# A change to a kernel

A Trainium2 kernel in raw Bass. Each change is traced through the code before it is run; then its result is given, and at the end why.

## The inputs

From the reference program:

~~~python
D_MODEL = 2048
BATCH = 1
SEQ = 256
DEPTH = 1
EPS = 1e-6
NEG_INF = -1e30
FORCE = 1e9
ROPE_THETA = 500000.0
Q_BLOCK = 128
MLA_HEADS = 16
MLA_NOPE = 128
MLA_ROPE = 64
MLA_QK = MLA_NOPE + MLA_ROPE
MLA_V = 128
MLA_Q_RANK = 512
MLA_KV_RANK = 512
NSA_HEADS = 16
NSA_GROUPS = 4
NSA_HPG = NSA_HEADS // NSA_GROUPS
NSA_DK = 192
NSA_DV = 128
NSA_ROPE = NSA_DK // 4
CMP_LEN = 32
CMP_STRIDE = 16
CMP_HIDDEN_K = 4 * NSA_DK
CMP_HIDDEN_V = 4 * NSA_DV
SLC_LEN = 64
SLC_TOPK = 16
WINDOW = 512
SLC_Q_CHUNK = 32
N_BRANCHES = 2
D_FF = -(-8 * D_MODEL // (3 * 256)) * 256
IN_SIZES = (
    MLA_Q_RANK, MLA_KV_RANK, MLA_ROPE,
    NSA_HEADS * NSA_DK,
    NSA_GROUPS * NSA_DK, NSA_GROUPS * NSA_DV,
    NSA_GROUPS * NSA_DK, NSA_GROUPS * NSA_DV,
    NSA_GROUPS * NSA_DK, NSA_GROUPS * NSA_DV,
    NSA_HEADS * 3,
    N_BRANCHES * D_MODEL,
)
D_IN = sum(IN_SIZES)
kernel_name = "hybrid_mla_nsa_gated_swiglu"
~~~

The reference program's inputs, by name, type and shape:

~~~text
x: float32 [1, 256, 2048]
attn_norm_g: float32 [1, 2048]
w_in: float32 [1, 2048, 12144]
mla_q_lat_g: float32 [1, 512]
mla_kv_lat_g: float32 [1, 512]
mla_w_uq: float32 [1, 512, 3072]
mla_w_uk: float32 [1, 512, 2048]
mla_w_uv: float32 [1, 512, 2048]
mla_q_norm_g: float32 [1, 192]
mla_k_norm_g: float32 [1, 192]
nsa_q_norm_g: float32 [1, 192]
nsa_k_norm_g: float32 [1, 3, 192]
cmp_pe_k: float32 [1, 32, 192]
cmp_pe_v: float32 [1, 32, 128]
cmp_k_w1: float32 [1, 6144, 768]
cmp_k_b1: float32 [1, 768]
cmp_k_w2: float32 [1, 768, 192]
cmp_k_b2: float32 [1, 192]
cmp_v_w1: float32 [1, 4096, 512]
cmp_v_b1: float32 [1, 512]
cmp_v_w2: float32 [1, 512, 128]
cmp_v_b2: float32 [1, 128]
w_proj_mla: float32 [1, 2048, 2048]
w_proj_nsa: float32 [1, 2048, 2048]
w_out: float32 [1, 2048, 2048]
ffn_norm_g: float32 [1, 2048]
w_ffn_gate: float32 [1, 2048, 5632]
w_ffn_up: float32 [1, 2048, 5632]
w_ffn_down: float32 [1, 5632, 2048]
~~~

## The kernel

This version passes the check below. Parts that the changes do not touch are left out, as marked.

~~~python
from contextlib import ExitStack, nullcontext
import concourse.bass as bass
from concourse import mybir
F32 = mybir.dt.float32
F32R = mybir.dt.float32r
BF16 = mybir.dt.bfloat16
ALU = mybir.AluOpType
ACT = mybir.ActivationFunctionType
AXX = mybir.AxisListType.X
P = 128
D = 2048
SEQ = 256
TT = SEQ // P
KD = D // P
EPS = 1e-6
HEADS, GROUPS = 16, 4
HPG = HEADS // GROUPS
DK, DV = 192, 128
RANK = 512
MLA_NOPE, MLA_ROT, NSA_ROT = 128, 64, 48
# ... lines 21 to 26 stand in the diff
KF = D_FF // P
N = 512
NT = D // N
FT = D_FF // N
SCALE = DK ** -0.5
# ... lines 32 to 34 left out
O_Q = O_KR + MLA_ROT
O_KC = O_Q + HEADS * DK
O_VC = O_KC + GROUPS * DK
O_KS = O_VC + GROUPS * DV
O_VS = O_KS + GROUPS * DK
O_KW = O_VS + GROUPS * DV
O_VW = O_KW + GROUPS * DK
# ... lines 42 to 51 stand in the diff
                 first=False, last=False, off=None, w=None, c0=None, c1=None, h=None):
        self.kind, self.kinds, self.bank, self.which, self.tile, self.pair = kind, kinds, bank, which, tile, pair
        self.slot, self.job, self.lo, self.hi, self.h = slot, job, lo, hi, h
        self.weight, self.col, self.lhs, self.chunk, self.m, self.width, self.rows = weight, col, lhs, chunk, m, width, rows
        self.step, self.start, self.first, self.last = step, start, first, last
        self.off, self.w, self.c0, self.c1 = off, w, c0, c1
        self.base, self.per, self.ahead = {}, {}, None
# ... lines 59 to 61 left out
def transfers(u):
    return 1 if u.lhs == "fk" else 2
def number(phases):
    seen = {}
    for ph in phases:
# ... lines 67 to 74 left out
        per = {k: local[k] - seen.get(k, 0) for k in local}
# ... lines 76 to 85 left out
def count(s, i, kind, more=0):
    n, per = s.base.get(kind, 0) + more, s.per.get(kind, 0)
    return i * per + n if per else n
# ... lines 89 to 92 left out
def tile_units(out, weight, col, lhs, chunks, width, per_unit, rows=P, k0=0, **about):
    steps = []
    for c in range(0, chunks, per_unit):
        m = min(per_unit, chunks - c)
        steps.append(Step("unit", ("unit",), bank=out, weight=weight, col=col, lhs=lhs, chunk=k0 + c, m=m,
                          width=width, rows=rows, first=c == 0, last=c + m == chunks, **about))
    return steps
def weave(units, extras):
    steps = []
    for k, u in enumerate(units):
        steps.append(u)
        steps += extras.get(k, [])
    for k in sorted(extras):
        if k >= len(units):
            steps += extras[k]
    return steps
def done(bank, what, taken=False, **about):
    return Step("done_" + what, ("tile" + bank,) + ("taken",) * taken, bank=bank, **about)
# ... lines 111 to 116 left out
def turn_heads(which, a, b, before=0):
# ... lines 118 to 134 left out
def merge_extras(*many):
    out = {}
    for e in many:
        for k, v in e.items():
            out.setdefault(k, []).extend(v)
    return out
# ... lines 141 to 185 stand in the diff
    u += tile_units("B", "mla_w_uq", 0, "cq", 4, 2 * DK, 2, step=4 * DK)
    u += tile_units("A", "mla_w_uq", 2 * DK, "cq", 4, 2 * DK, 2, step=4 * DK)
    u += tile_units("B", "mla_w_uv", 0, "ckv", 4, N, 2, step=N)
    u += tile_units("A", "w_in", O_GM, "x", KD, N, 2, step=N)
    ex = {1: [done("A", "mla_k", taken=True), k_sq("mla")],
# ... lines 191 to 197 left out
    u = tile_units("A", "ks_kw", 0, "x", KD, 2 * DK, 2, step=DK)
    u += tile_units("B", "vs_vw", 0, "x", KD, 2 * DV, 4, step=DV)
    u += tile_units("A", "w_in", O_Q, "x", KD, 2 * DK, 2, step=4 * DK)
    u += tile_units("B", "w_in", O_Q + 2 * DK, "x", KD, 2 * DK, 2, step=4 * DK)
    u += tile_units("A", "w_proj_mla", 0, "om", KD, N, 2, step=N)
    ex = {7: [done("A", "nsa_k", taken=True), k_sq("nsa")],
# ... lines 204 to 212 left out
    def merged(back):
        u = tile_units("A", "w_in", O_GM + D, "x", KD, N, 2, step=N, start=0 if not back else N)
        u += tile_units("B", "w_proj_nsa", 0, "on", KD, N, 2, step=N, start=0 if not back else N)
        ex = {7: [done("A", "gate_n")], 15: [Step("done_y_n", ("tileB", "merged"), bank="B", tile=back)]}
# ... lines 217 to 223 left out
    for n in range(NT):
        bank = "AB"[n % 2]
        what, t = ("turn_h", n - 1) if n else ("turn_merged", NT - 1)
        ex = {k + 1: [Step(what, ("fill", "sfill"), pair=k, tile=t)] for k in range(2)}
        g += weave(tile_units(bank, "w_out", n * N, "m", KD, N, 2), ex) + [done(bank, "h", tile=n)]
    phases.append(Phase(g))
    def ffn(back):
        u = tile_units("A", "w_ffn_gate", 0, "x", KD, N, 2, step=N, start=N if back else 0)
        u += tile_units("B", "w_ffn_up", 0, "x", KD, N, 2, step=N, start=N if back else 0)
        ex = {7: [Step("done_ff_gate", ("tileA", "ff"), bank="A")], 15: [done("B", "ff_up")]}
# ... lines 234 to 243 left out
    for n in range(NT):
        bank = "AB"[n % 2]
        u = tile_units(bank, "w_ffn_down", n * N, "ff", KF, N, 2)
        ex = {2: [Step("turn_ff", ("fill", "sfill"), pair=0, tile=FT - 1)], 3: [Step("turn_ff", ("fill", "sfill"), pair=1, tile=FT - 1)]} if n == 0 else {}
# ... lines 248 to 250 left out
def build(nc, A, out):
    PH = schedule()
    with ExitStack() as ctx:
        def sem(name):
            return ctx.enter_context(nc.semaphore(name))
        base = [nc.sbuf_base]
        def at(name, shape, dt, off):
            off = (off + 31) // 32 * 32
# ... lines 259 to 274 left out
        ident = sb("ident", [P, P])
# ... lines 276 to 292 left out
        FIXED = base[0]
        KB = 1024
        def over(name, shape, dt, kb):
            return at(name, shape, dt, FIXED + int(kb * KB))
# ... lines 297 to 323 stand in the diff
        qkT_m = over("qkT_m", [HALF, 8, 2 * SEQ], F32, 76)
        v_m = over("v_m", [P, TT, HPG, DV], F32, 92)
        on = [over(f"on_{p}", [P, HEADS, SEQ], F32R, 64 + 16 * k) for k, p in enumerate(("hi", "lo"))]
        qkT_n = over("qkT_n", [HALF, 6, 2 * SEQ], F32, 0)
        v_n = over("v_n", [P, TT, 2, DV], F32, 12)
# ... lines 329 to 335 left out
        ps = [ctx.enter_context(nc.psum_tensor(f"ps{b}", [P, 512], F32)) for b in range(8)]
        BANK = {"A": (ps[0], ps[1]), "B": (ps[2], ps[3])}
        S, TP, OP, QT = ps[4], ps[5], ps[6], ps[7]
        rx, hrx, msx = small[:, 0:2], small[:, 2:4], small[:, 4:6]
        ms, rs = small[:, 8:24], small[:, 24:40]
# ... lines 341 to 351 left out
        const = sem("const")
        const0 = sem("const0")
        bias_in = sem("bias_in")
        x_in = [sem(f"x_in{q}") for q in range(NT)]
# ... lines 356 to 358 left out
        hi_made, split, used = sem("hi_made"), sem("split"), sem("used")
        free = {"A": sem("freeA"), "B": sem("freeB")}
        filled, fill_hi, fill_out = sem("filled"), sem("fill_hi"), sem("fill_out")
# ... lines 362 to 365 left out
        flat_made, flat_hi, flat_out = sem("flat_made"), sem("flat_hi"), sem("flat_out")
        scored, negmax, exped, probs = sem("scored"), sem("negmax"), sem("exped"), sem("probs_ready")
        turned, pt_out, valued, o_hi, o_free = sem("turned"), sem("pt_out"), sem("valued"), sem("o_hi"), sem("o_free")
        act_tmp, dve_tmp = {}, {}
        acted = {k: sem("acted_" + k) for k in ("hidden_k", "hidden_v", "gate_m", "gate_n", "ff", "krg")}
        made = {k: sem("made_" + k) for k in ("hidden_k", "hidden_v", "cmp_k", "cmp_v", "merged", "h", "ff", "gates", "arg_k", "arg_v", "shared_key")}
# ... lines 372 to 385 left out
        def pieces(u, i, k):
            r0, r1 = u.chunk * u.rows, (u.chunk + u.m) * u.rows
            step = u.step
            dst = raw[0:u.rows, k, 0:u.m * u.width].rearrange("p (c n) -> p c n", c=u.m)
            def src(name, col, width):
# ... lines 391 to 412 left out
        def halves(u):
            b = BANK[u.bank]
            if u.lhs == "fk":
                return [(0, 0, 512, b[0]), (0, 512, HID_K, b[1])]
            if u.lhs in ("fv", "hk", "hv"):
                return [(0, 0, u.width, b[0])]
            return [(t, 0, u.width, b[t]) for t in range(TT)]
# ... lines 420 to 426 stand in the diff
            (cos_n[:], A["cos_n"].rearrange("(t p) c -> p t c", p=P)), (sin_n[:], A["sin_n"].rearrange("(t p) c -> p t c", p=P)),
            (cos_c[:], A["cos_c"]), (sin_c[:], A["sin_c"]),
            (g_head[:, 0, :], A["mla_q_norm_g"].partition_broadcast(P)), (g_head[:, 1, :], A["mla_k_norm_g"].partition_broadcast(P)),
            (g_head[:, 2, :], A["nsa_q_norm_g"].partition_broadcast(P)),
# ... lines 431 to 437 left out
        def _(sp):
            for u, i in walk(sp, PH):
                if u.kind != "unit":
                    continue
# ... lines 442 to 454 stand in the diff
            us = [s for s in ph.steps if s.kind == "unit"]
            nxt = []
            for q in PH[n + 1:]:
                nxt += [s for s in q.steps if s.kind == "unit"]
# ... lines 459 to 472 left out
        def split_hi(act, s, i, more, rows, n, loads):
            k = slot_of(s, more)
            per = s.per.get(f"load{k}", 0)
            act.wait_ge(loaded[k], i * (16 * per) + 16 * loads if per else 16 * loads)
            wait(act, used, count(s, i, "unit", more + 1 - RING))
            nc.scalar.activation(whi[0:rows, k, 0:n], raw[0:rows, k, 0:n], ACT.Copy).then_inc(hi_made, 1)
        def split_lo(dve, s, i, more, rows, n, loads):
            k = slot_of(s, more)
            wait(dve, hi_made, count(s, i, "unit", more + 1))
            nc.vector.tensor_tensor(wlo[0:rows, k, 0:n], raw[0:rows, k, 0:n], whi[0:rows, k, 0:n].bitcast(F32),
                                    ALU.subtract).then_inc(split, 1)
        FB = [QT, TP, S, OP]
        PAIRED = ("turn_merged", "turn_h", "turn_ff")
# ... lines 486 to 494 stand in the diff
            return s.job if s.which == "mla" else s.job // 2
        def branches(s):
            b = [(0, P, 0), (P, 3 * P, 1)]
            return b + [(3 * P, 3 * P + CROWS, s.job % 2)] if s.which == "nsa" else b
# ... lines 499 to 503 left out
        def _(act):
            for dst, src in consts[:NFIRST]:
                act.dma_start(dst, src).then_inc(const0, 16)
            def copy(dst, src, **kw):
                return nc.scalar.activation(dst, src, ACT.Copy, **kw)
            def turn_split(s, i, src, hi, gain=None):
                wait(act, filled, count(s, i, "fill", 1))
                for c in range(src.shape[1]):
                    kw = {"scale": gain[:, c:c + 1]} if gain is not None else {}
                    ins = copy(hi[:, c, :], src[:, c, :], **kw)
                ins.then_inc(fill_hi, 1)
            first = True
            for s, i in walk(act, PH):
                k = s.kind
# ... lines 518 to 538 stand in the diff
                    act.wait_ge(half_rstd, 1)
                    for t in range(TT):
                        copy(kr[:, t, :], BANK[s.bank][t][:, 0:MLA_ROT], scale=rx[:, t:t + 1])
                        ins = nc.scalar.activation(gsig[:, t * 48:t * 48 + 48], BANK[s.bank][t][:, MLA_ROT:MLA_ROT + 48],
                                                   ACT.Tanh, scale=hrx[:, t:t + 1])
                    ins.then_inc(free[s.bank], 1)
                elif k == "done_lat":
                    act.wait_ge(used, count(s, i, "unit"))
                    for t in range(TT):
                        ins = copy(lat[:, t, s.which, :], BANK[s.bank][t][:, :], scale=rx[:, t:t + 1])
# ... lines 549 to 561 stand in the diff
                    act.wait_ge(made["arg_" + s.which], 1)
                    a = hid_a[:, hidden_cols(s.which)]
                    nc.scalar.activation(a, a, ACT.Tanh, scale=0.7978845608028654).then_inc(acted["hidden_" + s.which], 1)
                elif k == "turn_hidden":
                    wait(act, filled, count(s, i, "fill", 1))
                    n = s.c1 - s.c0
                    copy(hT[0][:, s.c0:s.c1, :], QT[:, 0:n * CROWS].rearrange("p (c n) -> p c n", c=n)).then_inc(fill_hi, 1)
                elif k == "turn_cmp":
                    wait(act, filled, count(s, i, "fill", 1))
                    copy(kcT[:], QT[0:HALF, 0:2 * CROWS].rearrange("p (c n) -> p c n", c=2)).then_inc(fill_out, 1)
                elif k == "done_mla_k":
                    act.wait_ge(used, count(s, i, "unit"))
# ... lines 574 to 576 left out
                elif k == "done_mla_q":
                    act.wait_ge(used, count(s, i, "unit"))
# ... lines 579 to 581 left out
                elif k in ("k_sq", "q_sq"):
                    n, w = (HPG, MLA_NOPE) if s.which == "mla" and k == "k_sq" else (2, DK)
                    nc.scalar.drain()
                    for t in range(TT):
                        for q in range(n):
                            m = ms[:, t * n + q:t * n + q + 1] if k == "k_sq" else ms_q[:, 2 * (s.h + q) + t:2 * (s.h + q) + t + 1]
                            ins = nc.scalar.activation(squares[:, t * n + q, 0:w], BANK[s.bank][t][:, q * w:(q + 1) * w], ACT.Square,
                                                       scale=DK ** -0.5 if s.which == "mla" else norm_x[:, t:t + 1], accum_out=m)
                    ins.then_inc(free[s.bank], 1)
                elif k == "done_mla_v":
                    act.wait_ge(used, count(s, i, "unit"))
                    for t in range(TT):
                        ins = copy(v_m[:, t, :, :], BANK[s.bank][t][:, :].rearrange("p (h n) -> p h n", h=HPG))
                    ins.then_inc(free[s.bank], 1)
                elif k in ("done_nsa_k", "done_nsa_q"):
                    act.wait_ge(used, count(s, i, "unit"))
                    h0 = 4 if k == "done_nsa_k" else s.h
                    for t in range(TT):
                        ins = copy(qk_n[:, t, h0:h0 + 2, :], BANK[s.bank][t][:, 0:2 * DK].rearrange("p (h n) -> p h n", h=2),
                                   scale=rx[:, t:t + 1])
                    ins.then_inc(taken, 1)
                elif k == "done_nsa_v":
                    act.wait_ge(used, count(s, i, "unit"))
                    for t in range(TT):
                        ins = copy(v_n[:, t, :, :], BANK[s.bank][t][:, 0:2 * DV].rearrange("p (h n) -> p h n", h=2),
                                   scale=rx[:, t:t + 1])
                    ins.then_inc(free[s.bank], 1)
                elif k == "done_gate_m":
                    act.wait_ge(used, count(s, i, "unit"))
                    for t in range(TT):
                        ins = nc.scalar.activation(M[:, t, bass.ds(i * N, N)], BANK[s.bank][t][:, :], ACT.Tanh, scale=hrx[:, t:t + 1])
                    ins.then_inc(free[s.bank], 1)
                elif k == "done_gate_n":
                    act.wait_ge(used, count(s, i, "unit"))
                    for t in range(TT):
                        ins = nc.scalar.activation(mt[:, t, :], BANK[s.bank][t][:, :], ACT.Tanh, scale=hrx[:, t:t + 1])
                    ins.then_inc(free[s.bank], 1)
                elif k == "turn_heads":
                    act.wait_ge(filled, count(s, i, "fill", 1))
                    copy(head_view(s.which)[1][:, s.lo, :], QT[0:HALF, :]).then_inc(fill_out, 1)
# ... lines 622 to 630 left out
                elif k == "turn_probs":
                    act.wait_ge(turned, count(s, i, "turn_probs", 1))
                    if s.which == "mla":
                        copy(pT[:, 0:3 * P], TP[:, 0:3 * P]).then_inc(pt_out, 1)
                    else:
                        copy(pT[:, 0:3 * P], TP[:, 0:3 * P])
                        copy(pT[0:CROWS, 3 * P:4 * P], TP[0:CROWS, 3 * P:4 * P]).then_inc(pt_out, 1)
                elif k == "values":
                    if s.last:
# ... lines 640 to 642 left out
                        copy(o[:, bass.ds(i * HPG + r, 1), :].rearrange("p a n -> p (a n)"), OP[:, 0:SEQ]).then_inc(o_hi, 1)
                elif k == "turn_merged":
                    hi = mT[0]
# ... lines 646 to 653 left out
                elif k == "done_ff_gate":
                    act.wait_ge(h_rstd, 1)
                    act.wait_ge(used, count(s, i, "unit"))
                    act.wait_ge(filled, count(s, i, "fill"))
                    for t in range(TT):
# ... lines 659 to 665 stand in the diff
                elif k == "load_x":
                    act.wait_ge(valued, count(s, i, "values"))
                    act.dma_start(h[:], A["x"].rearrange("(t p) n -> p t n", p=P)).then_inc(xt_in, 16)
                elif k == "done_down":
                    act.wait_ge(free[s.bank], count(s, i, "tile" + s.bank, 1))
                    cols = slice(s.tile * N, (s.tile + 1) * N)
                    act.dma_start(out.rearrange("(t p) n -> p t n", p=P)[:, :, cols], h[:, :, cols]).then_inc(stored, 16)
            act.wait_ge(stored, 16 * NT)
        @block.vector
        def _(dve):
            def fence():
                nc.vector.drain()
            def turn_split(s, i, src, hi, lo, gain=None):
                wait(dve, fill_hi, count(s, i, "sfill", 1))
# ... lines 680 to 685 left out
                ins.then_inc(fill_out, 1)
# ... lines 687 to 689 left out
            nc.vector.memset(ms_kr, 0.0).then_inc(o_free, 1)
            fence()
            first = True
            for s, i in walk(dve, PH):
                k = s.kind
# ... lines 695 to 711 stand in the diff
                    c0 = 2 * s.pair
                    turn_split(s, i, f, xT_hi[:, c0:c0 + 2, :], xT_lo[:, c0:c0 + 2, :], gcols[:, c0:c0 + 2])
                elif k == "x_squares":
                    dve.wait_ge(x_in[s.tile], 16)
                    q = s.tile
                    for t in range(TT):
                        square_sum(x_sb[:, t, q * N:(q + 1) * N], hss[:, t * NT + q:t * NT + q + 1], rot[:].rearrange("p a n -> p (a n)"))
                elif k == "x_ms":
# ... lines 720 to 726 stand in the diff
                elif k == "done_krg":
                    dve.wait_ge(free[s.bank], count(s, i, "tile" + s.bank, 1))
                    nc.vector.tensor_scalar(gsig, gsig, 0.5, 0.5, ALU.mult, ALU.add)
                    fence()
                    gv = gsig.rearrange("p (t h b) -> p t h b", t=TT, b=3)
                    for j in range(2):
                        for t in range(TT):
                            nc.vector.tensor_copy(gates[:, :, j, t:t + 1], gv[:, t, :, 1 + j:2 + j])
                        nc.vector.tensor_copy(gates[:, :, j, 2:3], gv[:, j, :, 0:1])
# ... lines 736 to 761 stand in the diff
                elif k == "lat_b":
                    dve.wait_ge(rstd_ready, count(s, i, "ms"))
                    for t in range(TT):
                        ins = nc.vector.scalar_tensor_tensor(out=lat[:, t, s.which, :], in0=lat[:, t, s.which, :], scalar=rs[:, t:t + 1],
                                                             in1=g_lat[:, s.which, :], op0=ALU.mult, op1=ALU.mult)
# ... lines 767 to 770 left out
                elif k in ("done_hidden_k", "done_hidden_v"):
# ... lines 772 to 774 left out
                    dve.wait_ge(used, count(s, i, "unit"))
# ... lines 776 to 779 left out
                    ins.then_inc(free[s.bank], 1)
# ... lines 781 to 793 left out
                elif k == "turn_hidden":
                    n = s.c1 - s.c0
                    wait(dve, fill_hi, count(s, i, "sfill", 1))
                    nc.vector.tensor_tensor(hT[1][:, s.c0:s.c1, :], QT[:, 0:n * CROWS].rearrange("p (c n) -> p c n", c=n),
                                            hT[0][:, s.c0:s.c1, :].bitcast(F32), ALU.subtract).then_inc(fill_out, 1)
                elif k == "done_cmp_k":
                    dve.wait_ge(used, count(s, i, "unit"))
                    nc.vector.tensor_tensor(kc[:], BANK[s.bank][0][0:CROWS, 0:DK], b2[:, 0:DK], ALU.add).then_inc(free[s.bank], 1)
                    fence()
                    square_sum(kc[:], ms[0:CROWS, 8:9], junk[0:CROWS].rearrange("p a n -> p (a n)")[:, 0:DK])
                    nc.vector.tensor_scalar(ms[0:CROWS, 8:9], ms[0:CROWS, 8:9], 1.0 / DK, EPS, ALU.mult, ALU.add).then_inc(made["cmp_k"], 1)
                elif k == "done_cmp_v":
                    dve.wait_ge(used, count(s, i, "unit"))
                    nc.vector.tensor_tensor(v_c[:], BANK[s.bank][0][0:CROWS, 0:DV], b2[:, DK:], ALU.add).then_inc(free[s.bank], 1)
# ... lines 808 to 821 left out
                elif k == "gains":
                    dve.wait_ge(const, 16 * (NCONST - NFIRST))
# ... lines 824 to 837 left out
                    dve.wait_ge(free["B"], count(s, i, "tileB"))
# ... lines 839 to 850 left out
                    nc.vector.tensor_tensor(x2, q4[2], q4[3], ALU.add).then_inc(made["shared_key"], 1)
# ... lines 852 to 891 left out
                elif k == "values":
                    if s.last:
# ... lines 894 to 896 left out
                        hi, lo = (o[q][:, bass.ds(i * HPG + r, 1), :].rearrange("p a n -> p (a n)") for q in range(2))
# ... lines 898 to 949 left out
                        ins = nc.vector.scalar_tensor_tensor(out=ft[:, t, :], in0=ft[:, t, :], scalar=1.0, in1=BANK["A"][t][:, :],
                                                             op0=ALU.add, op1=ALU.mult)
# ... lines 952 to 956 left out
                        ins = nc.vector.scalar_tensor_tensor(out=ft[:, t, :], in0=ft[:, t, :], scalar=hs2[:, t:t + 1], in1=BANK["B"][t][:, :],
                                                             op0=ALU.mult, op1=ALU.mult)
# ... lines 959 to 969 left out
        def _(pool):
# ... lines 971 to 988 left out
            rsqrt(rx, msx, TT).then_inc(x_rstd, 1)
            pool.wait_ge(const, 16 * (NCONST - NFIRST))
            for s, i in walk(pool, PH):
                k = s.kind
                if k == "lat_a":
                    pool.wait_ge(ms_ready, count(s, i, "ms", 1))
                    rsqrt(rs[:, 0:TT], ms[:, 0:TT], TT).then_inc(rstd_ready, 1)
                elif k == "done_cmp_k":
                    pool.wait_ge(made["cmp_k"], 1)
                    rsqrt(rs[0:CROWS, 8:9], ms[0:CROWS, 8:9], 1, CROWS).then_inc(cmp_rstd, 1)
# ... lines 999 to 1001 left out
                elif k == "shared_key":
                    pool.wait_ge(made["shared_key"], 1)
                elif k == "k_sq":
                    n = HPG if s.which == "mla" else 2
                    m = ms[:, 0:TT * n]
                    pool.wait_ge(free["A"], count(s, i, "tileA"))
# ... lines 1008 to 1013 left out
                    rsqrt(rs[:, 0:TT * n], ms[:, 0:TT * n], TT * n).then_inc(rstd_ready, 1)
# ... lines 1015 to 1021 left out
                elif k == "k_scale" and s.which == "nsa":
                    pool.wait_ge(scaled, count(s, i, "scale", 1))
                    rotate(qk_n, 4, 0, NSA_ROT // 2, (cos_n[:], sin_n[:], cos_n[:], sin_n[:]))
                elif k == "q_sq":
# ... lines 1026 to 1029 left out
                    pool.wait_ge(free[s.bank], count(s, i, "tile" + s.bank))
# ... lines 1031 to 1039 left out
        def _(pe):
            def turn(dst, src, rows=P):
                return nc.tensor.transpose(dst, src, ident[0:rows, 0:rows])
            def turn_pair(src, cols, bank):
                for c in range(2):
                    for t in range(TT):
                        ins = turn(bank[:, c * SEQ + t * P:c * SEQ + (t + 1) * P], src[:, t, cols + c * P:cols + (c + 1) * P])
                return ins
            for s, i in walk(pe, PH):
                k = s.kind
                if k in PAIRED:
                    pe.wait_ge(fill_out, count(s, i, "fill", -1))
                elif "fill" in s.kinds and k not in ("setup", "turn_x"):
                    pe.wait_ge(fill_out, count(s, i, "fill"))
                if k == "unit":
                    if s.first:
                        wait(pe, free[s.bank], count(s, i, "tile" + s.bank))
                        if s.pair is not None:
                            pe.wait_ge(fill_out, 2 + s.pair)
# ... lines 1059 to 1065 stand in the diff
                            wait(pe, fill_out, 1 + KD // 2)
                    elif s.pair is not None:
                        pe.wait_ge(fill_out, 2 + s.pair)
                    elif s.lhs in ("ff", "m") or s.weight == "w_ffn_gate":
                        if s.chunk >= (KF if s.lhs == "ff" else KD) - 4:
                            wait(pe, fill_out, count(s, i, "fill"))
                    pe.wait_ge(split, count(s, i, "unit", 1))
                    sl = slot_of(s)
                    outs = halves(s)
                    M_ = CROWS if s.lhs in ("fk", "fv", "hk", "hv") else P
                    for c in range(s.m):
                        first, last = s.first and c == 0, s.last and c == s.m - 1
                        for t, c0, c1, bank in outs:
                            dst = bank[0:M_, 0:c1 - c0]
# ... lines 1080 to 1082 left out
                            nc.tensor.matmul(dst, lhsT(s, 0, s.chunk + c, t), wl, start=False, stop=False)
                            ins = nc.tensor.matmul(dst, lhsT(s, 1, s.chunk + c, t), wh, start=False, stop=last)
                    ins.then_inc(used, 1)
                elif k == "setup":
                    pe.wait_ge(const0, 16 * NFIRST)
# ... lines 1088 to 1095 stand in the diff
                    pe.wait_ge(fill_out, max(1, count(s, i, "fill") - 3))
                    turn_pair(x_sb, 2 * s.pair * P, FB[s.bank]).then_inc(filled, 1)
# ... lines 1098 to 1111 stand in the diff
                elif k == "turn_hidden":
                    pe.wait_ge(made["hidden_" + ("k" if s.c0 < 6 else "v")], 1)
                    for c in range(s.c0, s.c1):
                        ins = turn(QT[:, (c - s.c0) * CROWS:(c - s.c0 + 1) * CROWS], hid[:, c * P:(c + 1) * P], CROWS)
                    ins.then_inc(filled, 1)
                elif k == "turn_cmp":
# ... lines 1118 to 1120 left out
                    ins.then_inc(filled, 1)
                elif k == "turn_heads":
                    X = head_view(s.which)[0]
                    pe.wait_ge(roped, count(s, i, "rope"))
                    pe.wait_ge(scaled, count(s, i, "scale"))
                    if s.job:
                        pe.wait_ge(pt_out, count(s, i, "turn_probs"))
                    for slot, bank in ((s.lo, QT), (s.hi, TP)):
# ... lines 1129 to 1131 left out
                        ins.then_inc(filled, 1)
                elif k == "scores":
                    T = head_view(s.which)[1]
                    r, kk = (s.job, HPG + s.job) if s.which == "mla" else (s.job // 2, HPG + s.job % 2)
                    pe.wait_ge(fill_out, count(s, i, "fill", -s.lo))
# ... lines 1137 to 1152 left out
                elif k == "turn_probs":
                    Pb = Pbs[:, s.job % 2, :]
                    pe.wait_ge(probs, count(s, i, "turn_probs", 1))
                    pe.wait_ge(fill_out, count(s, i, "fill"))
# ... lines 1157 to 1160 left out
                    ins.then_inc(turned, 1)
# ... lines 1162 to 1177 left out
                elif k == "turn_merged":
                    pe.wait_ge(made["merged"], count(s, i, "merged"))
                    turn_pair(mt, 2 * s.pair * P, FB[s.pair]).then_inc(filled, 1)
                elif k == "turn_h":
                    pe.wait_ge(free["AB"[s.tile % 2]], count(s, i, "tile" + "AB"[s.tile % 2]))
                    turn_pair(h, s.tile * N + 2 * s.pair * P, FB[s.pair]).then_inc(filled, 1)
                elif k == "turn_ff":
                    pe.wait_ge(free["B"], count(s, i, "tileB"))
# ... lines 1186 to 1227 left out
~~~

## The check

Each version is built for the chip and then run in the instruction-level simulator with its race detector on. The run must end, and the outputs must be finite and agree with the reference within bounds. A version can fail by a data race, a semaphore race, a deadlock, NaN or inf, wrong values, a read of memory that it has not written, or a refusal by the build. The simulator fills memory that was never written with NaN and refuses most reads of bytes that still belong to an earlier tile. The race detector takes semaphore waits and drains, with what follows from them, as order. Queue order serves between TensorE's matmuls and transposes, except in the row-tile case below; on another engine it does not order a compute instruction's write after an earlier compute instruction's read, whatever the distance. It also counts as data races, when nothing orders them, two engines on one PSUM bank and 32-partition quadrant, reads included; two matmuls from different row tiles of one tiling mode into one bank and quadrant; and two Pool instructions in which different Q7 cores both read or both write the same 16 partitions, the cores being counted from each operand's start partition. A wait on an engine's compute instruction covers its earlier compute instructions. Most reads of SBUF or PSUM bytes last written under another tensor's name are refused, padding included.

## Change 1, to the kernel above

~~~diff
--- before.py
+++ after.py
@@ -21,6 +21,7 @@
 CMP_LEN, CMP_STRIDE = 32, 16
 NCMP = (SEQ - CMP_LEN) // CMP_STRIDE + 1
 CROWS = GROUPS * NCMP
+FK_CHUNKS = CMP_LEN * DK // P
 HID_K, HID_V = 4 * DK, 4 * DV
 HALF = DK // 2
 D_FF = -(-8 * D // (3 * 256)) * 256
@@ -42,10 +43,12 @@
 O_GN = O_VW + GROUPS * DV
 O_GM = O_GN + HEADS * 3
 D_IN = O_GM + 2 * D
+K_COLS = (0, P, 2 * P - DK)
 RING = 4
 SLOT = 1024
 AHEAD = 3
-NCONST, NFIRST = 22, 3
+FIRST_WIDTH = 4 * DK
+NCONST, NFIRST = 23, 3
 class Step:
     def __init__(self, kind, kinds=(), bank=None, which=None, tile=None, pair=None, slot=None, job=None, lo=None, hi=None,
                  weight=None, col=None, lhs=None, chunk=None, m=None, width=None, rows=None, step=0, start=0,
@@ -141,45 +144,49 @@
 def schedule():
     def turn_x(c):
         return Step("turn_x", ("fill", "sfill"), pair=c, bank=c % 4)
-    first = tile_units("A", "w_in", O_KC, "x", KD, N, 2)
+    first = tile_units("A", "w_in", O_KC, "x", KD, 2 * DK, 2)
     for c, u in enumerate(first):
         u.pair = c
     ex = {c: [turn_x(c + 2)] for c in range(KD // 2 - 2)}
     for q in range(NT):
         ex[q + NT] = ex.get(q + NT, []) + [Step("x_squares", tile=q)]
     b = [Step("setup", ("fill",)), turn_x(0), turn_x(1)] + weave(first, ex)
-    b += weave(tile_units("B", "w_in", O_KC + N, "x", KD, N, 2),
-               {0: [Step("x_ms")], 2: [done("A", "kv", off=0, w=N)], 3: [Step("gains")]}) + [done("B", "kv", off=N, w=N)]
     def flat(which):
         return [[Step("flat_make", ("flat_make",), which=which)], [Step("flat_hi", ("flat_hi",), which=which)],
                 [Step("flat_lo", ("flat_lo",), which=which)]]
-    def turned(kind, slot=0):
-        return [Step("turn_" + kind, ("fill",), slot=slot)]
-    k0, k1, v = flat("k0"), flat("k1"), flat("v")
-    b += weave(tile_units("A", "w_in", O_KC + 2 * N, "x", KD, 256, 4), {0: turned("pe"), 1: turned("kc", 0), 2: turned("kc", 1), 3: turned("kc", 2)})
-    b += [done("A", "kv", off=2 * N, w=256)]
-    b += weave(tile_units("B", "kr_gates", 0, "x", KD, MLA_ROT + 3 * HEADS, 8), {0: turned("kc", 3), 1: k0[0]}) + [done("B", "krg")]
-    b += weave(tile_units("A", "w_in", 0, "x", KD, N, 2),
-               {0: k0[1], 1: k0[2], 2: k1[0] + turned("vc", 0), 3: k1[1] + turned("vc", 1), 4: k1[2], 5: v[0], 6: v[1], 7: v[2]})
-    b += [done("A", "lat", which=0)]
+    def turned(kind, slot=0, part=0):
+        return [Step("turn_" + kind, ("fill",), slot=slot, c0=part)]
+    k0, k1, k2, v = flat("k0"), flat("k1"), flat("k2"), flat("v")
+    b += weave(tile_units("B", "w_in", O_KC + 2 * DK, "x", KD, 2 * DK, 2),
+               {0: [Step("x_ms")], 2: [done("A", "kc", slot=0)], 3: turned("kc", 0, 0), 4: turned("kc", 0, 1), 5: turned("kc", 0, 2),
+                6: [Step("gains")]})
+    b += [done("B", "kc", slot=1)]
+    b += weave(tile_units("A", "w_in", O_VC, "x", KD, N, 2),
+               {0: turned("pe"), 1: turned("kc", 1, 0), 2: turned("kc", 1, 1), 3: turned("kc", 1, 2) + k0[0], 4: k0[1], 5: k0[2] + k1[0],
+                6: k1[1], 7: k1[2] + k2[0]})
+    b += [done("A", "vc")]
+    b += weave(tile_units("B", "w_in", 0, "x", KD, N, 2),
+               {0: k2[1] + turned("vc", 0), 1: k2[2] + turned("vc", 1), 2: v[0], 3: v[1], 4: v[2], 5: [Step("load_b")]})
+    b += [done("B", "lat", which=0)]
     def lat_turn(which, pair):
         return [Step("turn_lat", ("fill", "sfill"), which=which, pair=pair)]
-    fk = tile_units("B", "cmp_k_w1", 0, "fk", CMP_LEN * 2, HID_K, 1, rows=HALF)
-    ckv = tile_units("A", "w_in", RANK, "x", KD, N, 2)
-    ex = {4: [Step("lat_a", ("ms",), which=0)], 7: [Step("lat_b", ("scale",), which=0)], 10: lat_turn(0, 0), 12: lat_turn(0, 1),
-          16: [Step("shared_key")], 20: [Step("load_b")]}
+    fk = tile_units("A", "cmp_k_w1", 0, "fk", FK_CHUNKS, HID_K, 1)
+    ckv = tile_units("B", "w_in", RANK, "x", KD, N, 2)
+    ex = {4: [Step("lat_a", ("ms",), which=0)], 7: [Step("lat_b", ("scale",), which=0)], 10: lat_turn(0, 0), 12: lat_turn(0, 1)}
     for n in range(5):
-        ex.setdefault(12 + 10 * n, []).append(ckv[n])
+        ex.setdefault(9 + 8 * n, []).append(ckv[n])
     b += weave(fk, ex)
-    fv = tile_units("B", "cmp_v_w1", 0, "fv", CMP_LEN, HID_V, 2)
-    w2k = tile_units("A", "cmp_k_w2", 0, "hk", HID_K // P, DK, 3)
+    fv = tile_units("A", "cmp_v_w1", 0, "fv", CMP_LEN, HID_V, 2)
+    w2k = tile_units("B", "cmp_k_w2", 0, "hk", HID_K // P, DK, 3)
     w2v = tile_units("A", "cmp_v_w2", 0, "hv", HID_V // P, DV, 4)
-    b += [done("B", "hidden_k"), ckv[5], Step("tanh", which="k")]
-    b += weave(fv, {0: [ckv[6]], 1: [Step("gelu", which="k")], 2: [ckv[7], done("A", "lat", which=1)],
+    b += [done("A", "hidden_k"), ckv[5], Step("tanh", which="k")]
+    b += weave(fv, {0: [ckv[6]], 1: [Step("gelu", which="k")], 2: [ckv[7], done("B", "lat", which=1)],
                     3: [Step("turn_hidden", ("fill", "sfill"), c0=0, c1=4)], 4: [Step("turn_hidden", ("fill", "sfill"), c0=4, c1=6)],
-                    5: [Step("lat_a", ("ms",), which=1)], 6: w2k + [done("A", "cmp_k")], 7: [Step("lat_b", ("scale",), which=1)],
+                    5: [Step("lat_a", ("ms",), which=1)], 6: w2k + [done("B", "cmp_k")], 7: [Step("lat_b", ("scale",), which=1)],
                     8: [Step("cmp_norm", ("cmp_norm",))], 9: lat_turn(1, 0), 10: lat_turn(1, 1), 12: [Step("turn_cmp", ("fill",))]})
-    b += [done("B", "hidden_v"), Step("tanh", which="v"), Step("gelu", which="v"), Step("turn_hidden", ("fill", "sfill"), c0=6, c1=10)]
+    krg = tile_units("B", "kr_gates", 0, "x", KD, MLA_ROT + 3 * HEADS, 8)
+    b += [done("A", "hidden_v"), krg[0], Step("tanh", which="v"), krg[1], done("B", "krg"), Step("gelu", which="v"),
+          Step("shared_key"), Step("turn_hidden", ("fill", "sfill"), c0=6, c1=10)]
     b += w2v + [done("A", "cmp_v")]
     phases = [Phase(b)]
     u = tile_units("A", "mla_w_uk", 0, "ckv", 4, N, 2, step=N)
@@ -297,27 +304,28 @@
         latT = [[over(f"lat{w}_{p}", [P, 4, SEQ], F32R, 4 * (2 * w + k)) for k, p in enumerate(("hi", "lo"))] for w in range(2)]
         x_sb = over("x_sb", [P, TT, D], F32, 16)
         rows_sb = over("rows_sb", [2 * KD, P], F32, 32)
-        pe_k_sb = over("pe_k_sb", [CMP_LEN, DK], F32, 32.5)
-        pe_v_sb = over("pe_v_sb", [CMP_LEN, DV], F32, 33.25)
-        fk = [over(f"fk_{p}", [HALF, 2 * CMP_LEN, CROWS], F32R, 16 + 15 * k) for k, p in enumerate(("hi", "lo"))]
-        fv = [over(f"fv_{p}", [P, CMP_LEN, CROWS], F32R, 46 + 7.5 * k) for k, p in enumerate(("hi", "lo"))]
-        lat = over("lat", [P, TT, 2, RANK], F32, 61)
-        kv = over("kv", [P, TT, 1280], F32, 69)
-        kc_turned = over("kc_turned", [HALF, GROUPS, 2, SEQ], F32, 79)
-        vc_turned = over("vc_turned", [P, GROUPS, SEQ], F32, 87)
-        flat = over("flat", [P, CMP_LEN, CROWS], F32, 91)
-        g_lat = over("g_lat", [P, 2, RANK], F32, 98.5)
-        cos_m = over("cos_m", [P, TT, MLA_ROT // 2], F32, 102.5)
-        sin_m = over("sin_m", [P, TT, MLA_ROT // 2], F32, 102.75)
-        peT_k = over("peT_k", [HALF, 2, CMP_LEN], F32, 103)
-        peT_v = over("peT_v", [P, CMP_LEN], F32, 103.25)
-        junk = over("junk", [P, 4, 64], F32, 103.5)
-        hid = over("hid", [CROWS, HID_K + HID_V], F32, 69)
-        hid_a = over("hid_a", [CROWS, HID_K + HID_V], F32, 74)
-        b1 = over("b1", [CROWS, HID_K + HID_V], F32, 79)
-        hT = [over(f"hT_{p}", [P, 10, CROWS], F32R, 84 + 2.5 * k) for k, p in enumerate(("hi", "lo"))]
-        kc = over("kc", [CROWS, DK], F32, 89)
-        b2 = over("b2", [CROWS, DK + DV], F32, 90)
+        pe_k_sb = over("pe_k_sb", [CMP_LEN, 2 * P], F32, 32.5)
+        pe_v_sb = over("pe_v_sb", [CMP_LEN, DV], F32, 33.5)
+        fk = [over(f"fk_{p}", [P, FK_CHUNKS, CROWS], F32R, 16 + 11.25 * k) for k, p in enumerate(("hi", "lo"))]
+        fv = [over(f"fv_{p}", [P, CMP_LEN, CROWS], F32R, 38.5 + 7.5 * k) for k, p in enumerate(("hi", "lo"))]
+        lat = over("lat", [P, TT, 2, RANK], F32, 53.5)
+        kc_in = over("kc_in", [P, TT, GROUPS, 2 * P], F32, 61.5)
+        vc_in = over("vc_in", [P, TT, GROUPS * DV], F32, 69.5)
+        kc_turned = over("kc_turned", [P, GROUPS, 3, SEQ], F32, 73.5)
+        vc_turned = over("vc_turned", [P, GROUPS, SEQ], F32, 85.5)
+        flat = over("flat", [P, CMP_LEN, CROWS], F32, 89.5)
+        g_lat = over("g_lat", [P, 2, RANK], F32, 97.25)
+        cos_m = over("cos_m", [P, TT, MLA_ROT // 2], F32, 101.5)
+        sin_m = over("sin_m", [P, TT, MLA_ROT // 2], F32, 101.75)
+        peT_k = over("peT_k", [P, 3, CMP_LEN // 2], F32, 102)
+        peT_v = over("peT_v", [P, CMP_LEN], F32, 102.25)
+        junk = over("junk", [P, 4, 64], F32, 102.5)
+        hid = over("hid", [CROWS, HID_K + HID_V], F32, 61.5)
+        hid_a = over("hid_a", [CROWS, HID_K + HID_V], F32, 66.5)
+        b1 = over("b1", [CROWS, HID_K + HID_V], F32, 73.5)
+        hT = [over(f"hT_{p}", [P, 10, CROWS], F32R, 78.5 + 2.5 * k) for k, p in enumerate(("hi", "lo"))]
+        kc = over("kc", [CROWS, DK], F32, 83.5)
+        b2 = over("b2", [CROWS, DK + DV], F32, 85.5)
         M = over("M", [P, TT, D], F32, 16)
         om = [over(f"om_{p}", [P, HEADS, SEQ], F32R, 32 + 16 * k) for k, p in enumerate(("hi", "lo"))]
         qk_m = over("qk_m", [P, TT, 8, DK], F32, 64)
@@ -420,7 +428,7 @@
         consts = (
             (rows_sb[0:KD, :], A["attn_norm_g"].rearrange("(c p) -> c p", p=P)),
             (rows_sb[KD:2 * KD, :], A["ffn_norm_g"].rearrange("(c p) -> c p", p=P)),
-            (ident[:], A["ident"]), (pe_k_sb[:], A["cmp_pe_k"]), (pe_v_sb[:], A["cmp_pe_v"]),
+            (ident[:], A["ident"]), (pe_k_sb[:, 0:DK], A["cmp_pe_k"]), (pe_k_sb[:, DK:], A["cmp_pe_k"][:, 0:2 * P - DK]), (pe_v_sb[:], A["cmp_pe_v"]),
             (identb[:], A["identb"]), (maskb[:], A["maskb"]),
             (cmaskb[:], A["cmaskb"].rearrange("(t p) g c -> p t g c", p=P)),
             (cos_m[:], A["cos_m"].rearrange("(t p) c -> p t c", p=P)), (sin_m[:], A["sin_m"].rearrange("(t p) c -> p t c", p=P)),
@@ -442,13 +450,14 @@
                 q = u.pair
                 if q is not None and q < NT:
                     sp.dma_start(x_sb[:, :, q * N:(q + 1) * N], A["x"].rearrange("(t p) n -> p t n", p=P)[:, :, q * N:(q + 1) * N]).then_inc(x_in[q], 16)
-                elif q == NT:
-                    for dst, src in consts[NFIRST:]:
-                        sp.dma_start(dst, src).then_inc(const, 16)
                 k = slot_of(u)
                 wait(sp, split, count(u, i, "unit", 1 - RING))
                 for dst, src in pieces(u, i, k):
                     sp.dma_start(dst, src).then_inc(loaded[k], 16)
+                n = NFIRST + 2 * (u.base.get("unit", 0) - NT)
+                if not u.per and n >= NFIRST:
+                    for dst, src in consts[n:n + 2]:
+                        sp.dma_start(dst, src).then_inc(const, 16)
         def landed(u):
             return u.base.get(f"load{u.slot}", 0) + transfers(u)
         for n, ph in enumerate(PH):
@@ -486,9 +495,9 @@
         def head_view(which):
             return (qk_m, qkT_m, rot_m, MLA_NOPE, MLA_ROT // 2) if which == "mla" else (qk_n, qkT_n, rot_n, 0, NSA_ROT // 2)
         def flat_part(s, part):
-            if s.which == "v":
-                return fv[part][:]
-            return fk[part][:, int(s.which[1])::2, :]
+            return fv[part][:] if s.which == "v" else fk[part][:, int(s.which[1])::3, :]
+        def flat_of(s):
+            return flat[:] if s.which == "v" else flat[:, 0:CMP_LEN // 2, :]
         def hidden_cols(which):
             return slice(0, HID_K) if which == "k" else slice(HID_K, HID_K + HID_V)
         def query(s):
@@ -518,21 +527,29 @@
                 if k == "unit":
                     if first:
                         for m in range(1, AHEAD):
-                            split_hi(act, s, i, m, P, SLOT, transfers(s))
+                            split_hi(act, s, i, m, P, FIRST_WIDTH, transfers(s))
                         first = False
                     if s.ahead:
                         split_hi(act, s, i, AHEAD, *s.ahead)
                 elif k == "setup":
-                    split_hi(act, s, i, 0, P, SLOT, 2)
+                    split_hi(act, s, i, 0, P, FIRST_WIDTH, 2)
                 elif k == "turn_x":
                     f = FB[s.bank][:, :].rearrange("p (c n) -> p c n", c=2)
                     act.wait_ge(fill_out, 1)
                     turn_split(s, i, f, xT_hi[:, 2 * s.pair:2 * s.pair + 2, :], gcols[:, 2 * s.pair:2 * s.pair + 2])
-                elif k == "done_kv":
+                elif k == "done_kc":
                     act.wait_ge(x_rstd, 1)
-                    act.wait_ge(used, KD // 2 if s.off == 0 else count(s, i, "unit"))
-                    for t in range(TT):
-                        ins = copy(kv[:, t, s.off:s.off + s.w], BANK[s.bank][t][:, 0:s.w], scale=rx[:, t:t + 1])
+                    act.wait_ge(used, KD // 2 if s.slot == 0 else count(s, i, "unit"))
+                    for t in range(TT):
+                        b, dst = BANK[s.bank][t], kc_in[:, t, 2 * s.slot:2 * s.slot + 2, :]
+                        x = b[:, 0:2 * DK].rearrange("p (g n) -> p g n", g=2)
+                        copy(dst[:, :, 0:DK], x, scale=rx[:, t:t + 1])
+                        ins = copy(dst[:, :, DK:], x[:, :, 0:2 * P - DK], scale=rx[:, t:t + 1])
+                    ins.then_inc(free[s.bank], 1)
+                elif k == "done_vc":
+                    act.wait_ge(used, count(s, i, "unit"))
+                    for t in range(TT):
+                        ins = copy(vc_in[:, t, :], BANK[s.bank][t][:, :], scale=rx[:, t:t + 1])
                     ins.then_inc(free[s.bank], 1)
                 elif k == "done_krg":
                     act.wait_ge(used, count(s, i, "unit"))
@@ -549,13 +566,19 @@
                     ins.then_inc(free[s.bank], 1)
                 elif k == "turn_kc":
                     wait(act, filled, count(s, i, "fill", 1))
-                    copy(kc_turned[:, s.slot, :, :].rearrange("p c n -> p (c n)"), QT[0:HALF, :]).then_inc(fill_out, 1)
+                    src = QT[:, :].rearrange("p (g n) -> p g n", g=2)
+                    dst = kc_turned[:, 2 * s.slot:2 * s.slot + 2, s.c0, :]
+                    if s.c0 == 1:
+                        copy(dst[0:64], src[0:64])
+                        copy(dst[64:P, :, 0:SEQ - 1], src[64:P, :, 1:SEQ]).then_inc(fill_out, 1)
+                    else:
+                        copy(dst, src).then_inc(fill_out, 1)
                 elif k == "turn_vc":
                     wait(act, filled, count(s, i, "fill", 1))
                     copy(vc_turned[:, 2 * s.slot:2 * s.slot + 2, :].rearrange("p c n -> p (c n)"), QT[:, :]).then_inc(fill_out, 1)
                 elif k == "flat_hi":
                     act.wait_ge(flat_made, count(s, i, "flat_make"))
-                    copy(flat_part(s, 0), flat[0:P if s.which == "v" else HALF]).then_inc(flat_hi, 1)
+                    copy(flat_part(s, 0), flat_of(s)).then_inc(flat_hi, 1)
                 elif k == "turn_lat":
                     turn_split(s, i, QT[:, :].rearrange("p (c n) -> p c n", c=2), latT[s.which][0][:, 2 * s.pair:2 * s.pair + 2, :])
                 elif k == "tanh":
@@ -659,7 +682,7 @@
                         ins = nc.scalar.activation(ft[:, t, :], BANK["A"][t][:, :], ACT.Tanh, scale=rh2[:, t:t + 1])
                     ins.then_inc(acted["ff"], 1)
                 elif k == "load_b":
-                    act.wait_ge(flat_out, 3)
+                    act.wait_ge(flat_out, 4)
                     for dst, src in ((b1[:, 0:HID_K], A["cmp_k_b1"]), (b1[:, HID_K:], A["cmp_v_b1"]),
                                      (b2[:, 0:DK], A["cmp_k_b2"]), (b2[:, DK:], A["cmp_v_b2"])):
                         act.dma_start(dst, src.partition_broadcast(CROWS)).then_inc(bias_in, 16)
@@ -695,17 +718,21 @@
                 if k == "unit":
                     if first:
                         for m in range(1, AHEAD):
-                            split_lo(dve, s, i, m, P, SLOT, None)
+                            split_lo(dve, s, i, m, P, FIRST_WIDTH, None)
                         first = False
                     if s.ahead:
                         split_lo(dve, s, i, AHEAD, *s.ahead)
                 elif k == "setup":
                     dve.wait_ge(filled, 1)
                     nc.vector.tensor_copy(gcols[:], QT[:, 0:2 * KD]).then_inc(fill_out, 1)
-                    split_lo(dve, s, i, 0, P, SLOT, None)
+                    split_lo(dve, s, i, 0, P, FIRST_WIDTH, None)
                 elif k == "turn_pe":
                     dve.wait_ge(filled, count(s, i, "fill", 1))
-                    nc.vector.tensor_copy(peT_k[:], QT[0:HALF, 32:96].rearrange("p (c n) -> p c n", c=2))
+                    q3 = QT[:, 0:3 * CMP_LEN].rearrange("p (c l o) -> p c l o", c=3, o=2)
+                    nc.vector.tensor_copy(peT_k[:, 0, :], q3[:, 0, :, 0])
+                    nc.vector.tensor_copy(peT_k[0:64, 1, :], q3[0:64, 1, :, 0])
+                    nc.vector.tensor_copy(peT_k[64:P, 1, :], q3[64:P, 1, :, 1])
+                    nc.vector.tensor_copy(peT_k[:, 2, :], q3[:, 2, :, 1])
                     nc.vector.tensor_copy(peT_v[:], QT[:, 96:128]).then_inc(fill_out, 1)
                 elif k == "turn_x":
                     f = FB[s.bank][:, :].rearrange("p (c n) -> p c n", c=2)
@@ -720,7 +747,7 @@
                     nc.vector.tensor_reduce(msx, hss.rearrange("p (t n) -> p t n", t=TT), AXX, ALU.add)
                     fence()
                     nc.vector.tensor_scalar(msx, msx, 1.0 / D, EPS, ALU.mult, ALU.add).then_inc(ms_x, 1)
-                elif k == "done_kv" and s.off == 0:
+                elif k == "done_kc" and s.slot == 0:
                     dve.wait_ge(x_rstd, 1)
                     nc.vector.tensor_scalar(norm_x, rx, DK ** -0.5, None, ALU.mult)
                     nc.vector.tensor_scalar(hrx, rx, 0.5, None, ALU.mult).then_inc(half_rstd, 1)
@@ -736,26 +763,25 @@
                 elif k == "flat_make":
                     dve.wait_ge(fill_out, count(s, i, "fill"))
                     wait(dve, flat_out, count(s, i, "flat_lo"))
-                    n = P if s.which == "v" else HALF
-                    if s.which == "v":
-                        src, pe = vc_turned, peT_v[:, :]
-                    else:
-                        c = int(s.which[1])
-                        src, pe = kc_turned[:, :, c, :], peT_k[:, c, :]
                     for half in range(2):
-                        a = src[:, :, half * CMP_STRIDE:half * CMP_STRIDE + NCMP * CMP_STRIDE].rearrange("p g (b l) -> p l g b", l=CMP_STRIDE)
-                        l0 = half * CMP_STRIDE
-                        ins = nc.vector.tensor_tensor(flat[0:n, l0:l0 + CMP_STRIDE, :].rearrange("p l (g b) -> p l g b", g=GROUPS), a,
-                                                      pe[:, l0:l0 + CMP_STRIDE].unsqueeze(2).unsqueeze(3).to_broadcast([n, CMP_STRIDE, GROUPS, NCMP]),
+                        t0 = half * CMP_STRIDE
+                        if s.which == "v":
+                            src, pe, step, first = vc_turned, peT_v, 1, 0
+                        else:
+                            c = int(s.which[1])
+                            src, pe, step, first = kc_turned[:, :, c, :], peT_k[:, c, :], 2, c // 2
+                        a = src[:, :, t0:t0 + NCMP * CMP_STRIDE].rearrange("p g (b l) -> p l g b", l=CMP_STRIDE)[:, first::step]
+                        n = CMP_STRIDE // step
+                        ins = nc.vector.tensor_tensor(flat[:, half * n:half * n + n, :].rearrange("p l (g b) -> p l g b", g=GROUPS), a,
+                                                      pe[:, half * n:half * n + n].unsqueeze(2).unsqueeze(3).to_broadcast([P, n, GROUPS, NCMP]),
                                                       ALU.add)
                     ins.then_inc(flat_made, 1)
                 elif k == "flat_lo":
                     dve.wait_ge(flat_hi, count(s, i, "flat_hi"))
-                    nc.vector.tensor_tensor(flat_part(s, 1), flat[0:P if s.which == "v" else HALF], flat_part(s, 0).bitcast(F32),
+                    nc.vector.tensor_tensor(flat_part(s, 1), flat_of(s), flat_part(s, 0).bitcast(F32),
                                             ALU.subtract).then_inc(flat_out, 1)
                 elif k == "lat_a":
-                    b = "AB"[s.which]
-                    dve.wait_ge(free[b], count(s, i, "tile" + b))
+                    dve.wait_ge(free["B"], count(s, i, "tileB"))
                     for t in range(TT):
                         square_sum(lat[:, t, s.which, :], ms[:, t:t + 1], rot[:].rearrange("p a n -> p (a n)"))
                     nc.vector.tensor_scalar(ms[:, 0:2], ms[:, 0:2], 1.0 / RANK, EPS, ALU.mult, ALU.add).then_inc(ms_ready, 1)
@@ -1059,7 +1085,7 @@
                         elif s.lhs != "x" or s.weight == "w_ffn_gate":
                             wait(pe, fill_out, count(s, i, "fill"))
                             if s.lhs in ("fk", "fv"):
-                                pe.wait_ge(flat_out, 3 if s.lhs == "fv" else 2)
+                                pe.wait_ge(flat_out, 4 if s.lhs == "fv" else 3)
                             if s.lhs in ("om", "on"):
                                 pe.wait_ge(o_free, count(s, i, "head", 1))
                         else:
@@ -1088,8 +1114,8 @@
                     turn(QT[:, 0:2 * KD], rows_sb[:], 2 * KD).then_inc(filled, 1)
                 elif k == "turn_pe":
                     pe.wait_ge(const, 16 * (NCONST - NFIRST))
-                    for c in range(2):
-                        turn(QT[0:HALF, 32 + 32 * c:64 + 32 * c], pe_k_sb[:, c * HALF:(c + 1) * HALF], CMP_LEN)
+                    for c, c0 in enumerate(K_COLS):
+                        turn(QT[:, c * CMP_LEN:(c + 1) * CMP_LEN], pe_k_sb[:, c0:c0 + P], CMP_LEN)
                     turn(QT[:, 96:128], pe_v_sb[:], CMP_LEN).then_inc(filled, 1)
                 elif k == "turn_x":
                     pe.wait_ge(x_in[s.pair // 2], 16)
@@ -1098,14 +1124,14 @@
                 elif k == "turn_kc":
                     pe.wait_ge(free["A"], count(s, i, "tileA"))
                     pe.wait_ge(free["B"], count(s, i, "tileB"))
-                    for c in range(2):
+                    c0 = K_COLS[s.c0]
+                    for g in range(2):
                         for t in range(TT):
-                            o = s.slot * DK + c * HALF
-                            ins = turn(QT[0:HALF, c * SEQ + t * P:c * SEQ + (t + 1) * P], kv[:, t, o:o + HALF])
+                            ins = turn(QT[:, g * SEQ + t * P:g * SEQ + (t + 1) * P], kc_in[:, t, 2 * s.slot + g, c0:c0 + P])
                     ins.then_inc(filled, 1)
                 elif k == "turn_vc":
                     pe.wait_ge(free["A"], count(s, i, "tileA"))
-                    turn_pair(kv, GROUPS * DK + 2 * s.slot * P, QT).then_inc(filled, 1)
+                    turn_pair(vc_in, 2 * s.slot * P, QT).then_inc(filled, 1)
                 elif k == "turn_lat":
                     pe.wait_ge(scaled, count(s, i, "scale"))
                     turn_pair(lat[:, :, s.which, :], 2 * s.pair * P, QT).then_inc(filled, 1)
~~~

### Trace

1. The hunks, in order.
- `FK_CHUNKS` = 32·192/128 = 48; `K_COLS` = (0, 128, 64); `FIRST_WIDTH` = 768; `NCONST` 23.
- `schedule`: new tile order A kc0, B kc1, A vc, B lat0, A fk with B ckv woven in, A fv, B w2k, B krg, A w2v; four flats k0, k1, k2, v.
- SBUF overlays moved; `kv` becomes `kc_in` and `vc_in`; K buffers use 128 partitions.
- `consts`: one more DMA, into `pe_k_sb[:, DK:]`.
- SP: constants issued two per unit.
- `flat_part`, `flat_of`.
- ACT: `done_kc`, `done_vc`, `turn_kc` with a shifted copy, `load_b` waits `flat_out` 4.
- DVE: `turn_pe`, `flat_make`, `flat_lo`; `lat_a` waits `free["B"]`.
- PE: `flat_out` 4 and 3; `turn_pe`, `turn_kc`, `turn_vc` into `QT`.

2. Does the layout match `cmp_k_w1`? Row l·192+d. Chunk 3m holds l=2m, d 0..127. Chunk 3m+1 holds l=2m, d 128..191, then l=2m+1, d 0..63. Chunk 3m+2 holds l=2m+1, d 64..191. `kc_in` columns 192..255 repeat d 0..63, so part 1 (columns 128..255) gives both halves, and `src[64:P, :, 1:SEQ]` shifts the upper half by one token. `first = c // 2` is 0, 0, 1 with step 2. `peT_k` takes o=0; 0 below and 1 above partition 64; 1. `fk[part][:, c::3, :]` puts l index `half*8+j` at m. The layouts agree.

3. Is the unwritten column read? `kc_turned[64:P, g, 1, 255]` is never written. For c=1, half 1, the tokens are 16 + 16b + l, b ≤ 14, l even ≤ 14, highest 254. Token 255 is read only for c=2, which `copy(dst, src)` writes in full.

4. Constants. Units 4, 5, …, 13 give n = 3, 5, …, 21; `consts[21:23]` ends the list, 20 DMAs, `const` = 320 = 16·(23−3). Does `gains` (DVE, after unit 14, `const` ≥ 320) block a split that SP needs? SP's unit 13 waits `split` ≥ 13+1−4 = 10, and DVE has split through unit 17 before `gains`. Pool runs `rsqrt(rx…)` before its `const` wait. No cycle forms.

5. Overlay bytes, in KiB from `FIXED`: `pe_k_sb` 32.5–33.5, `pe_v_sb` 33.5–34; `fk` 48·60·4 = 11520 bytes = 11.25, so 16–27.25 and 27.25–38.5; `fv` 38.5–53.5; `lat` 53.5–61.5; `kc_in` 61.5–69.5; `vc_in` 69.5–73.5; `kc_turned` 73.5–85.5; `vc_turned` 85.5–89.5; `flat` 89.5–97; `g_lat` 97.25–101.25; `junk` to 103.5, below the former top of 104.5. Live neighbours do not overlap.

6. `fk` over `x_sb`, `rows_sb`, `pe_*_sb`. `flat_hi` k0 waits `flat_made` 1. `flat_make` waits `fill_out` for all fills, `turn_pe` and `turn_x` among them, and its increment covers DVE's earlier `x_squares`. The reuse is ordered through that chain.

7. `load_b` writes `b1` 73.5–78.5 over `kc_turned` and `b2` 85.5–86.75 over `vc_turned`. Their last readers are the `flat_make` steps, and `act.wait_ge(flat_out, 4)` follows `flat_lo` v on DVE. It stands after B lat0 unit 5, `flat_lo` v after unit 4, so the wait is met. `hid` and `hid_a` (61.5–71.5) are written after fk units that wait `flat_out` 3 and the `fill_out` count including both `turn_vc`.

8. `QT` fills. Each `turn_*` waits `fill_out` = count of earlier fills, so PE never writes while ACT or DVE reads. In `turn_pe` only DVE reads, in `turn_kc` only ACT. All PSUM reads start at partition 0 or 64 and are fp32, with one PSUM input each. In `flat_make` both SBUF inputs start at partition 0. The pattern `p l g b` has three free dims, as before, with l stepped by 2. Transposes from 32 rows and 128 rows into `QT` both start at row 0, separated by `fill_out`.

9. `flat` reuse. `flat_make` k1 stands after `flat_lo` k0 and waits `flat_out` 1, which orders the same-engine write after the read; k2 waits 2, v waits 3. `flat_hi` k1 writes other chunks of `fk[0]` than `flat_lo` k0 read.

10. Bank counts. `done_kc` slot 0 waits `used` 8 and gives `free["A"]` 1. `turn_kc` 0 waits A 1, B 0, while bank B accumulates elsewhere. `turn_kc` 1 waits B 1; `turn_vc` waits A 2. fk on A waits A 2. `ckv[0]` after fk unit 9 waits B 2. `lat_a` 0 waits B 2, `lat_a` 1 waits B 3 after `done("B", "lat", which=1)`. `w2k` waits B 3, krg B 4, `w2v` A 4. ckv places 9, 17, 25, 33, 41 are below 48. Increments of `free["B"]` alternate ACT, DVE (`cmp_k`), ACT (`krg`), each behind a tile whose first unit waited for the former count.

11. Which ACT reads of `rx` lost a wait? `done_vc` has no `x_rstd` wait, but ACT passed `act.wait_ge(x_rstd, 1)` in `done_kc`. `done_krg` keeps `half_rstd`.

12. The move of krg and `shared_key` to the end. `shared_key` on DVE waits `dve.wait_ge(free["B"], count(s, i, "tileB"))` = 5, which covers ACT's write of `kr`. Formerly it ran between `lat_turn(0, …)` and `done_hidden_k`; now it follows `gelu` v and precedes `turn_hidden` 6..10. Does its scratch meet earlier DVE readers unordered? `done_cmp_k` uses `junk`, `lat_a` uses `rot`. ACT reached `done_krg` after `turn_lat` 1, which waited `filled`, behind `scaled` from `lat_b` 1, so DVE work up to there is covered through `free["B"]`. `cmp_norm` is covered through `turn_cmp`, and `done_hidden_v` through `made["arg_v"]` in `tanh` v. These waits do not cover `done_krg`, `gelu` v and the splits under the krg units, and they touch `gsig`, `gates`, `hid`, `hid_a`, `raw`, `whi` and `wlo`. The bodies of `shared_key`, `gelu` and `cmp_norm` are left out.

13. Pool. `shared_key` formerly came between `lat_a` 0 and `lat_a` 1, so Pool held `made["shared_key"]` there. Now `lat_a` 1 rewrites `rs[:, 0:TT]` after `ms_ready` 2, a DVE increment later than `lat_b` 0, which covers that read. DVE's rewrite of `ms[:, 0:2]` follows its wait on `rstd_ready` 1. Pool takes `shared_key` after `done_cmp_k`, before `k_sq`.

14. `hT` (78.5–83.5) and `kc` (83.5–84.25) overlay `kc_turned`, read last before `flat_out` 3; they clear `b1` and `b2`. `turn_hidden` 6..10 waits `made["hidden_v"]`, and DVE reaches `gelu` v after `done_krg`, whose `free["B"]` 5 needs only krg units split three ahead. The first units load 2·384 = 768 columns, equal to `FIRST_WIDTH`; fk units load 768 on 128 rows in one transfer. `pieces` for these is left out.

15. Weighing. The printed lines show matching layouts, consistent counts and ordered overlay reuse; no certain fault was found. The riskiest new accesses are the read of `kc_turned[64:P, :, 1, :]` beside its unwritten last column, closed by `[:, first::step]` with `first` 0, and the `b1`/`b2` DMAs, closed by `act.wait_ge(flat_out, 4)`. The remaining risk is a race around the moved `shared_key`, whose body is left out. The forecast is a pass.

Verdict before the run: it passes the check (chance of passing: 66 in 100).

### Result

The version failed with a data race.

~~~text
RaceCondition: Single-core race (core 0)
READ(raw_49) without proper synchronization with prior op WRITE(raw_49) that updates loaded1 to 240, but this READ only waited on loaded1 >= 224. The prior op is SDMA packets on HWDGE queue of SP (qSPDynamicHW) engines 0,1,2,3,4,5,6,7,8,9,10,11,12,13,14,15 (#82 on engine 0).
Prior Instruction I-235 :  SP DMACopy wait:S[split]>=26 out=[dt.float32@raw_49_set+1024:[[4096, 128], [1, 512]]] in=[dt.float32@in_w_in_dram_set+15544320:[[12144, 128], [1, 512]]] queue=qSPDynamicHW mode=Copy oob_is_err=True cce_op=AluOpType.bypass single_packet=False ant_dge_precooked=True  update:S[loaded1]+=16
Current Instruction I-3970 : DVE TensorTensor wait:S[hi_made]>=26 out=[dt.float32r@wlo_51_set+1024:[[4096, 128], [1, 768]]] in=[dt.float32@raw_49_set+1024:[[4096, 128], [1, 768]], dt.float32@whi_50_set+1024:[[4096, 128], [1, 768]]] op=AluOpType.subtract  update:S[split]++1
~~~

## Trying a fix

The DMA waits `split` >= 26 and writes chunk 10 of `w_in`, column 0: unit 29, slot 1. DVE's read waits `hi_made` >= 26, so it names unit 25, yet covers 768 columns. Unit 25 is 1024 wide; 768 is `FIRST_WIDTH`. The read therefore comes from DVE's opening loop under `if first:`, run a second time. The change's `flat_make` assigns `first` in the same function: `c // 2` is 1 for k2. Unit 24, the next one, splits units 25 and 26 again, after units 22 and 23 had done so; SP, released by the earlier split, already refills slot 1. The repair must keep the flag untouched. Another name for the offset does that; PE's own `first` guards no such loop.

~~~diff
--- before.py
+++ after.py
@@ -767,9 +767,9 @@
                         t0 = half * CMP_STRIDE
                         if s.which == "v":
-                            src, pe, step, first = vc_turned, peT_v, 1, 0
+                            src, pe, step, l0 = vc_turned, peT_v, 1, 0
                         else:
                             c = int(s.which[1])
-                            src, pe, step, first = kc_turned[:, :, c, :], peT_k[:, c, :], 2, c // 2
-                        a = src[:, :, t0:t0 + NCMP * CMP_STRIDE].rearrange("p g (b l) -> p l g b", l=CMP_STRIDE)[:, first::step]
+                            src, pe, step, l0 = kc_turned[:, :, c, :], peT_k[:, c, :], 2, c // 2
+                        a = src[:, :, t0:t0 + NCMP * CMP_STRIDE].rearrange("p g (b l) -> p l g b", l=CMP_STRIDE)[:, l0::step]
                         n = CMP_STRIDE // step
                         ins = nc.vector.tensor_tensor(flat[:, half * n:half * n + n, :].rearrange("p l (g b) -> p l g b", g=GROUPS), a,
~~~

With the offset named `l0`, DVE's `first` stays False after the first unit, so each unit is split once and `split` again counts what SP's wait assumes. The offsets 0, 0, 1 and the steps keep their values, and no count or overlay moves. What remains is a fault hidden behind this early stop: the moved `shared_key` and the left-out bodies around the new overlays. A pass is more likely than not. Chance of passing: 77 in 100.

The patched version passed the check.

The run confirms that, with the offset renamed, the version passes the whole check, the moved `shared_key` and the new overlays included; it does not speak for a chip, where the patched version was not run. The patch cures the fault: it takes out the surplus splits, adds no wait and gives up no part of the change. Renaming DVE's flag at `first = True` and its uses would have served as well.

## Why change 1 failed

By the check, outside TensorE's own queue, order comes from semaphore waits and drains and what follows from them; none ties a second read of a slot to its refill. Before the change `flat_make` never assigned `first`, so the priming ran once.

By the code a chip would be harmed too (not run): `wlo` could be rebuilt from a later unit's data, and two surplus `split` increments would let later waits pass early.

The trace in hindsight. Step 2 named the faulty assignment, "`first = c // 2` is 0, 0, 1 with step 2", and read it only as an index. Step 15 even used "`first` 0" to close a risk. No step asked whether the name was used elsewhere in the function. The printed DVE function shows `first = True` before the loop and `if first:` under `k == "unit"`, in a hunk that the change itself edits.

Step 14 checked that `FIRST_WIDTH` equals 768 but assumed that it serves only the first units; at unit 24 it is applied to slots holding 1024 columns. No step counted `split` increments past unit 17, so step 15's "consistent counts" is false: `split` runs two ahead from unit 24. Step 15 placed the remaining risk in the left-out `shared_key`, while the fault stood in printed lines; the patched version passed with `shared_key` where the change had put it. Step 8's "Each `turn_*`" is too wide, though it did not decide the case: `turn_x`, which also fills `QT`, waits for up to three fills fewer, and the `PAIRED` turns for one fewer; the turns that this change edits wait as the step says. The layout, overlay and constant counts of steps 2 to 5 recount correctly.

To carry over. When a change adds an assignment inside the loop that emits an engine's instructions, search the enclosing function for the same name, above all for a one-time flag. Carry each value it takes into the next trips, and recount the instructions and semaphore increments emitted.
